# A change to a kernel

A Trainium2 kernel in raw Bass. Each change is traced through the code before it is run; then its result is given, and at the end why.

## The inputs

From the reference program:

~~~python
D_MODEL = 2048
BATCH = 1
SEQ = 256
DEPTH = 2
N_A_LAYERS = DEPTH // 2
N_B_LAYERS = DEPTH - N_A_LAYERS
BLOCK_Q = 128
EPS = 1e-6
SB_HEADS = 16
SB_HEAD_DIM = D_MODEL // SB_HEADS
MLA_HEADS = 16
QK_NOPE = 128
QK_ROPE = 64
V_HEAD = 128
Q_LORA = 512
KV_LORA = 512
ROPE_BASE = 10000.0
PEER_HEADS = 8
N_KEYS = 128
N_EXPERTS = N_KEYS * N_KEYS
PEER_TOPK = 16
PEER_KEY_DIM = 256
PEER_HALF = PEER_KEY_DIM // 2
PEER_CHUNK = 128
kernel_name = 'hybrid_yoco_stickbreak_mla_peer'
_drawn_inputs = setup_inputs
def setup_inputs(seed: int = 0) -> dict:
    key = jax.random.key(seed)
    ks = jax.random.split(key, 24)
    def nrm(k, shape, scale):
        return jax.random.normal(k, shape, jnp.float32) * scale
    def gain(k, shape):
        return 1.0 + 0.01 * jax.random.normal(k, shape, jnp.float32)
    x = jax.random.normal(ks[0], (BATCH, SEQ, D_MODEL), jnp.float32)
    offsets = jax.random.randint(ks[1], (BATCH, 1), 0, 1024, dtype=jnp.int32)
    positions = (jnp.arange(SEQ, dtype=jnp.int32)[None, :] + offsets).astype(jnp.int32)
    return {
        'x': x,
        'positions': positions,
        'sb_norm_g': gain(ks[2], (N_A_LAYERS, D_MODEL)),
        'sb_w_qkv': nrm(ks[3], (N_A_LAYERS, D_MODEL, 3 * SB_HEADS * SB_HEAD_DIM), D_MODEL ** -0.5),
        'sb_w_o': nrm(ks[4], (N_A_LAYERS, SB_HEADS * SB_HEAD_DIM, D_MODEL), (SB_HEADS * SB_HEAD_DIM) ** -0.5),
        'kv_norm_g': gain(ks[5], (D_MODEL,)),
        'mla_w_dkv': nrm(ks[6], (D_MODEL, KV_LORA + QK_ROPE), D_MODEL ** -0.5),
        'mla_kv_latent_g': gain(ks[7], (KV_LORA,)),
        'mla_w_ukv': nrm(ks[8], (KV_LORA, MLA_HEADS * (QK_NOPE + V_HEAD)), KV_LORA ** -0.5),
        'mla_norm_g': gain(ks[9], (N_B_LAYERS, D_MODEL)),
        'mla_w_dq': nrm(ks[10], (N_B_LAYERS, D_MODEL, Q_LORA), D_MODEL ** -0.5),
        'mla_q_latent_g': gain(ks[11], (N_B_LAYERS, Q_LORA)),
        'mla_w_uq': nrm(ks[12], (N_B_LAYERS, Q_LORA, MLA_HEADS * (QK_NOPE + QK_ROPE)), Q_LORA ** -0.5),
        'mla_w_o': nrm(ks[13], (N_B_LAYERS, MLA_HEADS * V_HEAD, D_MODEL), (MLA_HEADS * V_HEAD) ** -0.5),
        'peer_norm_g': gain(ks[14], (DEPTH, D_MODEL)),
        'peer_w_q': nrm(ks[15], (DEPTH, D_MODEL, PEER_HEADS * PEER_KEY_DIM), D_MODEL ** -0.5),
        'peer_keys_1': nrm(ks[16], (DEPTH, PEER_HEADS, N_KEYS, PEER_HALF), PEER_HALF ** -0.5),
        'peer_keys_2': nrm(ks[17], (DEPTH, PEER_HEADS, N_KEYS, PEER_HALF), PEER_HALF ** -0.5),
        'peer_u': nrm(ks[18], (DEPTH, N_EXPERTS, D_MODEL), D_MODEL ** -0.5),
        'peer_v': nrm(ks[19], (DEPTH, N_EXPERTS, D_MODEL), PEER_HEADS ** -0.5),
        'final_norm_g': gain(ks[20], (D_MODEL,)),
    }
def setup_inputs(seed=0):
    import zlib
    import numpy as np
    out = dict(_drawn_inputs(seed))
    spreads = {}
    factors = {'kv_norm_g': 7.324,
     'mla_kv_latent_g': 7.757,
     'mla_norm_g': 8.0,
     'mla_q_latent_g': 8.0,
     'final_norm_g': 5.738}
    for name, (base, spread) in spreads.items():
        noise = np.random.default_rng([zlib.crc32(name.encode()), seed]).standard_normal(out[name].shape)
        drawn = base * np.exp(spread * noise) if base else spread * noise
        out[name] = __import__('jax').numpy.asarray(drawn.astype(out[name].dtype))
    for name, factor in factors.items():
        out[name] = (out[name] * factor).astype(out[name].dtype)
    return out
~~~

## The kernel

This version passes the check below. Parts that the changes do not touch are left out, as marked.

~~~python
from contextlib import ExitStack
import numpy as np
import concourse.bass as bass
from concourse import mybir
F32 = mybir.dt.float32
F32R = mybir.dt.float32r
U32 = mybir.dt.uint32
I32 = mybir.dt.int32
F16 = mybir.dt.float16
BF16 = mybir.dt.bfloat16
ALU = mybir.AluOpType
ACT = mybir.ActivationFunctionType
AX = mybir.AxisListType
P = 128
D = 2048
S = 256
NC_TOK = S // P
KT = D // P
HEADS = 16
# ... lines 20 to 32 left out
TILES = NKEYS
GROUP = 4
# ... lines 35 to 37 left out
STAGED = 2 * GROUP
# ... lines 39 to 61 left out
PHASE_UNITS = [("qk", 32), ("v", 16), ("wo", 16), ("wq0", 16), ("peer0", 2 * TILES),
               ("c", 4), ("rope", 1), ("dq", 4), ("kn", 4), ("uqr", 2), ("uqn", 4), ("mv", 4),
               ("mwo", 16), ("wq1", 16), ("peer1", 2 * TILES)]
PHASE_A = [("qk", 32), ("stick", 16), ("wq0", 16), ("peer0", TILES), ("kr", 1), ("ct", 2),
# ... lines 66 to 76 left out
A0, _ = starts(PHASE_A)
# ... lines 78 to 123 left out
        self.engine, self.semaphore, self.count = engine, semaphore, 0
    def do(self, instruction):
        instruction.then_inc(self.semaphore, 1)
        self.count += 1
    def sync(self):
        self.engine.wait_ge(self.semaphore, self.count)
def build_program(nc, x, x_t, positions, stream, keys, gains, final_g, inv_freq, out):
    with ExitStack() as ctx:
        def sem(name):
            return ctx.enter_context(nc.semaphore(name))
        def sb(name, shape, dt=F32):
            return ctx.enter_context(nc.sbuf_tensor(name, shape, dt))
# ... lines 136 to 163 left out
        qk_t = place("qk_t", 0, [P, 2 * HEADS, S])
# ... lines 165 to 184 left out
        rope_v = place("rope_v", 81, [P, 8 * HALF_ROPE])
        c_tok = place("c_tok", 84.5, [P, NC_TOK, LORA])
        kr_tok = place("kr_tok", 89, [P, NC_TOK, 2 * ROPE])
        kr_raw = place("kr_raw", 90, [ROPE, S])
        kr_t = place("kr_t", 89, [P, 2, S])
        ml_p = place("ml_p", 72, [P, 3, LIVE])
        ml_pt = place("ml_pt", 76.5, [P, ML_TURNED, LIVE])
        ml_stat = place("ml_stat", 88.5, [P, 3, 8])
        keys_sb = place("keys_sb", 0, [P, 2 * PEER_HEADS, NKEYS])
        pq_t = place("pq_t", 48, [P, 2 * PEER_HEADS, S])
        top_v = place("top_v", 10, [P, NC_TOK, PEER_HEADS, 2, TOPK])
        top_i = place("top_i", 12, [P, NC_TOK, PEER_HEADS, 2, TOPK], U32)
        top_f = place("top_f", 14, [P, NC_TOK, PEER_HEADS, 2, TOPK])
        cut = place("cut", 16, [P, NC_TOK, NKEYS])
        cand = place("cand", 17, [P, NC_TOK, TOPK * TOPK])
        cand_cut = place("cand_cut", 19, [P, NC_TOK, TOPK * TOPK])
        sel_v = place("sel_v", 21, [P, NC_TOK, PEER_HEADS, TOPK])
        sel_p = place("sel_p", 22, [P, NC_TOK, PEER_HEADS, TOPK], U32)
        pos_u = place("pos_u", 23, [P, 2, NC_TOK * P], U32)
        pos_f = place("pos_f", 25, [P, 2, NC_TOK * P])
        sel_f = place("sel_f", 27, [P, 3, NC_TOK, P])
        soft = place("soft", 30, [P, 4, NC_TOK * PEER_HEADS])
        match = place("match", 32, [P, TOPK, NC_TOK * P])
        expert = place("expert", 48, [P, NC_TOK, P])
        place_u = place("place_u", 50, [P, NC_TOK, P], U32)
        gate = place("gate", 52, [P, NC_TOK, P])
        zeros = [place(f"zeros{k}", at, [P, GROUP, S]) for k, at in enumerate((60, 73))]
        stage = place("stage", 83, [P, STAGED, S])
        acts = [place(f"acts{i}", 4 * i, [P, GROUP, S]) for i in range(2)]
        w_part = [place(f"w_part{i}", 8 + 4 * i, [P, GROUP, S]) for i in range(2)]
        wa = [place(f"wa{i}", 16 + 8 * i, [P, GROUP, 2, S], F32R) for i in range(2)]
        gain_row = place("gain_row", 0, [P, D])
        xt_in = place("xt_in", 72, [P, KT, S])
        row_junk = [place(f"row_junk{c}", 32 + 20 * c, [P, D]) for c in range(NC_TOK)]
        pos_i = place("pos_i", 40, [P, NC_TOK], I32)
        ang = place("ang", 41, [P, 6, NC_TOK * HALF_ROPE])
        invf = place("invf", 44, [P, HALF_ROPE])
        pos_f32 = place("pos_f32", 45, [P, NC_TOK])
        bank = [ctx.enter_context(nc.psum_tensor(f"bank{i}", [P, 512], F32)) for i in range(8)]
# ... lines 224 to 229 stand in the diff
        ps_out = [[bank[6], bank[7], bank[4], bank[5]], [bank[2], bank[3], bank[0], bank[1]]]
        w_dram = [nc.dram_tensor(f"w_rows{k}", (NKEYS, P, S), F32, kind="Internal").ap() for k in range(2)]
        a_dram = [nc.dram_tensor(f"act_rows{k}", (GROUPS, P, GROUP * S), F32, kind="Internal").ap() for k in range(2)]
        boot = sem("boot")
        gains_in = sem("gains_in")
        xt_landed = [sem(f"xt_landed{i}") for i in range(XT_PIECES)]
        xt_ready = sem("xt_ready")
        inv_ready = sem("inv_ready")
        inv_diag_ready = sem("inv_diag_ready")
        heads_scaled = sem("heads_scaled")
        x_in = [sem(f"x_in{c}") for c in range(NC_TOK)]
        consts = sem("consts")
        raw_in = [sem(f"raw_in{i}") for i in range(RAW_SLOTS)]
        hi_ready = [sem(f"hi_ready{i}") for i in range(HALF_SLOTS)]
        lo_ready = [sem(f"lo_ready{i}") for i in range(HALF_SLOTS)]
        used = [sem(f"used{i}") for i in range(HALF_SLOTS)]
        a_full, a_free = sem("a_full"), sem("a_free")
        b_full, b_free = sem("b_full"), sem("b_free")
        c_full, c_free = sem("c_full"), sem("c_free")
        dve_step = sem("dve_step")
        act_step = sem("act_step")
        stds = sem("stds")
        xn_ready = sem("xn_ready")
        gain_hi = sem("gain_hi")
        angles = sem("angles")
        trig = sem("trig")
        st_log = sem("st_log")
        st_soft = sem("st_soft")
        st_args = sem("st_args")
        st_exp = sem("st_exp")
        ot_hi = sem("ot_hi")
        o_full, o_free = sem("o_full"), sem("o_free")
        kr_ready = sem("kr_ready")
        rope_scaled = sem("rope_scaled")
        qr_ready = sem("qr_ready")
        qr_full = sem("qr_full")
        qr_copied = sem("qr_copied")
        mv_half = sem("mv_half")
        ml_max = sem("ml_max")
# ... lines 269 to 294 left out
        GRANTED = 2
# ... lines 296 to 350 left out
        def _(pool):
# ... lines 352 to 356 left out
            pool.affine_select(out=ident[:], in_=ident[:], compare_op=ALU.not_equal, fill=1.0, base=0,
                               pattern=[[-1, P]], channel_multiplier=1).then_inc(consts, 1)
            pool.wait_ge(consts, 5)
            pool.affine_select(out=neg_upper[:], in_=neg_upper[:], compare_op=ALU.is_ge, fill=NEG, base=0,
                               pattern=[[-1, P]], channel_multiplier=1).then_inc(consts, 1)
            for b in (0, 2):
                pool.affine_select(out=not_below[:, b, :], in_=not_below[:, b, :], compare_op=ALU.is_gt, fill=NEG,
                                   base=0, pattern=[[-1, P]], channel_multiplier=1).then_inc(consts, 1)
            pool.tensor_copy(ident_b[:], ident[:]).then_inc(consts, 1)
            pool.iota(token[:], pattern=[[P, NC_TOK]], base=0, channel_multiplier=1,
# ... lines 367 to 377 left out
            def scatter(layer):
# ... lines 379 to 381 left out
                for h in range(PEER_HEADS):
                    if h >= 1:
                        pool.wait_ge(scattered[h - 1], 16 * NC_TOK * TOPK * (layer + 1))
                    for c in range(NC_TOK):
                        for k in range(TOPK * h, TOPK * (h + 1)):
                            pool.indirect_dma_start(
                                rows, bass.IndirectOffsetOnAxis(ap=place_u[:, c, k:k + 1], axis=0), gate[:, c, k:k + 1],
                                None, compute_op=ALU.add).then_inc(scattered[h], 16)
# ... lines 390 to 398 left out
        def _(act):
# ... lines 400 to 448 left out
            def gains_hi(banks, first, full, fills, k_tiles, col, dst):
                for f in range(k_tiles // 2):
                    act.wait_ge(full, fills + f + 1)
                    for k in range(2):
                        kt = 2 * f + k
                        ins = act.activation(dst[:, kt, 0, :], banks[(first + f) % 2][:, k * S:(k + 1) * S], ACT.Copy,
                                             scale=gain_t[:, col + kt:col + kt + 1])
                    ins.then_inc(gain_hi, 1)
            def copy_heads(dst, h, idx, n, j):
                (_, s, k) = list(halves(n))[j]
                act.wait_ge(used[s], k + 1)
                act.activation(dst[:, h:h + 2, :].rearrange("p h t -> p (h t)"), ps_a[idx % 2][:],
                               ACT.Copy).then_inc(a_free, 1)
# ... lines 462 to 466 left out
            def squares(b_first, q):
                if q == QUARTERS - 2:
                    act.preload_act_table_set("sqrt_and_others")
                act.wait_ge(b_free, GRANTED + b_first + q + 1)
# ... lines 471 to 494 left out
            def store_acts(layer, g):
                act.wait_ge(gelu_done, layer * TILES + GROUP * (g + 1))
                at = GROUP * (g % 2)
                act.dma_start(a_dram[layer][g], stage[:, at:at + GROUP, :].rearrange("p h t -> p (h t)")).then_inc(
# ... lines 499 to 509 left out
            def peer(layer):
                base, out0 = U0[f"peer{layer}"], U0[f"peer{layer}"] + TILES
                a0 = A0[f"peer{layer}"]
                def gelu(t):
                    act.wait_ge(a_free, GRANTED + a0 + t + 1)
                    st = stage[:, t % STAGED, :]
# ... lines 516 to 522 left out
                for j in range(TILES):
                    split_hi(base + j + LEAD)
# ... lines 525 to 584 left out
            for i in range(STEPS):
# ... lines 586 to 591 left out
                if i < HEADS:
                    tmp = st_l[:, i % 2, :]
                    act.wait_ge(a_free, GRANTED + A0["stick"] + i + 1)
# ... lines 595 to 644 left out
            root_mean_square(lambda c: ps_b[B0["c"] % 2][c][:], lambda c: c_tok[:, c, :], LORA, 4,
                             lambda c: stat[:, 12 + c:13 + c])
            split_range(U0["rope"] + LEAD, U0["dq"] + 2 + LEAD)
            gains_hi(ps_a, A0["ct"], a_full, AF0["ct"], LT, G_LKV, c_t)
# ... lines 649 to 651 left out
            root_mean_square(lambda c: ps_b[B0["dq"] % 2][c][:], lambda c: c_tok[:, c, :], LORA, 8,
                             lambda c: stat[:, 12 + c:13 + c])
            for n in range(4):
                for j in range(2):
                    if (n, j) == (1, 1):
                        gains_hi(ps_c, C0["cqt"], c_full, C0["cqt"], LT, G_LQ, cq_t)
                    copy_heads(kn_t, 4 * n + 2 * j, A0["kn"] + 2 * n + j, U0["kn"] + n, j)
# ... lines 659 to 661 left out
            for j in range(2):
                copy_heads(qn_t, 2 * j, A0["uqn"] + j, U0["uqn"], j)
                split_hi(U0["uqn"] + LEAD, parts=(j,))
            def latent_hi(h):
                act.wait_ge(mo_full, h + 1)
                act.activation(ot_t[:, 0, h, :], ps_a[h % 2][:, 0:S], ACT.Copy).then_inc(mo_hi, 1)
            for s in range(ML_SLOTS):
# ... lines 669 to 676 left out
                if j == 0 and 1 <= nb <= 4:
                    unit_done(act, n - 1)
                    act.activation(mv_tok[:, 1, 512 * (nb - 1):512 * nb], ps_b[0][1][:], ACT.Copy).then_inc(mv_half, 1)
# ... lines 680 to 698 left out
                    act.activation(ml_pt[:, h % ML_TURNED, :], ps_turned[h % 2][:, 0:LIVE],
                                   ACT.Copy).then_inc(ml_copied, 1)
                if n < U0["mv"]:
                    q = n - U0["uqn"]
                    copy_heads(qn_t, 4 * q + 2 * j, A0["uqn"] + 2 * q + j, n, j)
                split_hi(n + LEAD, parts=(j,))
            output_product("mwo", "rows_p1", G_P1, begun=3)
            routing(1)
            peer(1)
            for c in range(NC_TOK):
                for q in range(QUARTERS):
                    at = slice(512 * q, 512 * (q + 1))
                    act.wait_ge(v_added, 2 * QUARTERS + c * QUARTERS + q + 1)
                    steps.do(act.activation(xn[:, c, at], x_res[:, c, at], ACT.Square,
                                            accum_out=square_parts[:, c, q:q + 1]))
                steps.sync()
                steps.do(act.activation(act_t[:, 0, 0, 0:QUARTERS], square_parts[:, c, :], ACT.Copy,
                                        accum_out=stat[:, c:c + 1]))
                steps.sync()
                act.activation(stat[:, c:c + 1], stat[:, c:c + 1], ACT.Sqrt, bias=eps_t[:, 0:1],
                               scale=1.0 / D).then_inc(stds, 1)
        @block.vector
        def _(dve):
            steps = Steps(dve, dve_step)
            def split_lo(n0, parts=(0, 1)):
                for j, s, k in halves(n0):
                    if not gpsimd_takes(n0, s) and n0 < N_UNITS and j in parts:
                        dve.wait_ge(hi_ready[s], k + 1)
                        half = raw[:, n0 % RAW_SLOTS, j * HALF:(j + 1) * HALF]
                        pieces = gain_pieces(n0, j)
                        if pieces is None:
                            dve.tensor_tensor(lo[:, s, :], half, hi[:, s, :].bitcast(F32),
                                              ALU.subtract).then_inc(lo_ready[s], 1)
                        else:
                            for col, at in pieces:
                                ins = dve.scalar_tensor_tensor(
                                    out=lo[:, s, at], in0=half[:, at], scalar=gain_t[:, col:col + 1],
                                    in1=hi[:, s, at].bitcast(F32), op0=ALU.mult, op1=ALU.subtract)
                            ins.then_inc(lo_ready[s], 1)
# ... lines 738 to 746 stand in the diff
                dve.wait_ge(stds, k + 1)
                inv = stat[:, col + 2:col + 2 + NC_TOK]
                steps.do(dve.reciprocal(inv, stat[:, col:col + NC_TOK]))
                steps.sync()
                for c in range(NC_TOK):
                    ins = dve.tensor_scalar(dst(c), rows(c), stat[:, col + 2 + c:col + 3 + c], None, ALU.mult)
                ins.then_inc(done, 1)
            def inverse(k):
                dve.wait_ge(stds, k + 1)
                dve.reciprocal(stat[:, 2:2 + NC_TOK], stat[:, 0:NC_TOK]).then_inc(inv_ready, 1)
            def spread_inverse(n):
                dve.wait_ge(inv_ready, n)
                for c in range(NC_TOK):
                    ins = dve.tensor_scalar(inv_diag[:, c, :], ident[:], stat[:, 2 + c:3 + c], None, ALU.mult)
                ins.then_inc(inv_diag_ready, 1)
            def inverse_row(phase):
                idx = C0[phase]
                dve.wait_ge(c_full, idx + 1)
                dve.tensor_copy(inv_row[:], ps_c[idx % 2][:, 0:S]).then_inc(c_free, 1)
                dve.wait_ge(c_free, GRANTED + idx + 1)
            def xt_lo(f):
                gain_count[0] += 1
                dve.wait_ge(gain_hi, gain_count[0])
                for kt in (2 * f, 2 * f + 1):
                    ins = dve.scalar_tensor_tensor(
                        out=act_t[:, kt, 1, :], in0=xt_in[:, kt, :], scalar=gain_t[:, G_SB + kt:G_SB + kt + 1],
                        in1=act_t[:, kt, 0, :].bitcast(F32), op0=ALU.mult, op1=ALU.subtract)
                ins.then_inc(xt_ready, 1)
            def rows_lo(phase, f, col):
                idx = C0[phase] + f
                gain_count[0] += 1
                dve.wait_ge(gain_hi, gain_count[0])
                if col is None:
                    dve.tensor_tensor(act_t[:, 2 * f:2 * f + 2, 1, :],
                                      ps_c[idx % 2][:].rearrange("p (k t) -> p k t", k=2),
                                      act_t[:, 2 * f:2 * f + 2, 0, :].bitcast(F32), ALU.subtract).then_inc(c_free, 1)
                    return
                for k in range(2):
                    kt = 2 * f + k
# ... lines 786 to 791 left out
            def gains_lo(banks, first, freed, k_tiles, col, dst):
                for f in range(k_tiles // 2):
                    gain_count[0] += 1
                    dve.wait_ge(gain_hi, gain_count[0])
                    for k in range(2):
                        kt = 2 * f + k
                        ins = dve.scalar_tensor_tensor(
                            out=dst[:, kt, 1, :], in0=banks[(first + f) % 2][:, k * S:(k + 1) * S],
                            scalar=gain_t[:, col + kt:col + kt + 1], in1=dst[:, kt, 0, :].bitcast(F32),
                            op0=ALU.mult, op1=ALU.subtract)
                    ins.then_inc(freed, 1)
            def copy_half_block(dst, col, last):
                unit_done(dve, last)
                dve.tensor_copy(dst[:, 0, col:col + 512], ps_b[0][0][:]).then_inc(b_free, 1)
            def scale_block(idx, dst, col, last):
                unit_done(dve, last)
                for c in range(NC_TOK):
                    ins = dve.tensor_scalar(dst[:, c, col:col + 512], ps_b[idx % 2][c][:], stat[:, 2 + c:3 + c], None,
                                            ALU.mult)
                ins.then_inc(b_free, 1)
            def add_block(idx, col, last):
                unit_done(dve, last)
                for c in range(NC_TOK):
                    r = x_res[:, c, col:col + 512]
                    ins = dve.tensor_tensor(r, r, ps_b[idx % 2][c][:], ALU.add)
# ... lines 817 to 830 left out
            def rotate_key(src, dst):
# ... lines 832 to 834 left out
                one, two = src[:, :, 0:HALF_ROPE], src[:, :, HALF_ROPE:ROPE]
                for x_, y_, where, op in ((one, two, 0, ALU.subtract), (two, one, HALF_ROPE, ALU.add)):
# ... lines 837 to 842 left out
                for c in range(NC_TOK):
                    ins = dve.tensor_scalar(dst[:, c, :].rearrange("p (w f) -> p w f", w=2),
# ... lines 845 to 848 left out
            def rotate(src, dst, c, heads):
# ... lines 850 to 853 left out
                one, two = src[:, :, 0:HALF_ROPE], src[:, :, HALF_ROPE:ROPE]
                for x_, y_, where, op in ((one, two, 0, ALU.subtract), (two, one, HALF_ROPE, ALU.add)):
# ... lines 856 to 858 left out
                    steps.do(dve.tensor_tensor(dst[:, :, where:where + HALF_ROPE], u, v, op))
                    steps.sync()
            def top16(src, values, indices, cut_at, released=None):
                for c in range(NC_TOK):
                    steps.do(dve.max(values(c)[:, 0:8], src(c)))
                steps.sync()
                for c in range(NC_TOK):
                    steps.do(dve.match_replace(cut_at(c), values(c)[:, 0:8], src(c), -3e38))
                for c in range(NC_TOK):
                    ins = dve.max_index(indices(c)[:, 0:8], values(c)[:, 0:8], src(c))
# ... lines 869 to 878 left out
            def route_unit(layer, u):
# ... lines 880 to 888 left out
                for c in range(NC_TOK):
                    steps.do(dve.tensor_tensor(
                        cand[:, c, :].rearrange("p (a b) -> p a b", a=TOPK),
                        top_v[:, c, h, 0, :].unsqueeze(2).to_broadcast([P, TOPK, TOPK]),
                        top_v[:, c, h, 1, :].unsqueeze(1).to_broadcast([P, TOPK, TOPK]), ALU.add))
# ... lines 894 to 897 left out
            def start_decoding(layer):
                steps.sync()
                dve.wait_ge(c_free, GRANTED + C0[f"wq{layer}"] + 2 * PEER_HEADS)
# ... lines 901 to 922 left out
            def sum_places(w, c):
                steps.sync()
                steps.do(dve.tensor_reduce(sel_f[:, w, c, :],
                                           match[:, :, c * P:(c + 1) * P].rearrange("p k s -> p s k"), AX.X, ALU.add))
            def finish_softmax(layer):
# ... lines 928 to 931 left out
                for c in range(NC_TOK):
                    steps.do(dve.scalar_tensor_tensor(out=expert[:, c, :], in0=sel_f[:, 0, c, :], scalar=float(NKEYS),
                                                      in1=sel_f[:, 1, c, :], op0=ALU.mult, op1=ALU.add))
                steps.do(dve.tensor_reduce(soft[:, 0, 0:n], e, AX.X, ALU.add))
                steps.sync()
                steps.do(dve.reciprocal(soft[:, 1, 0:n], soft[:, 0, 0:n]))
                steps.sync()
                for c in range(NC_TOK):
                    dve.tensor_scalar(place_u[:, c, :], expert[:, c, :], float(S), token[:, c:c + 1], ALU.mult, ALU.add)
                dve.tensor_tensor(gate[:].rearrange("p c (h k) -> p (c h) k", k=TOPK), e,
                                  soft[:, 1, 0:n].unsqueeze(2).to_broadcast([P, n, TOPK]), ALU.mult).then_inc(sel_ready, 1)
            def route_step(layer, i):
                n, r = divmod(i - ROUTE_AT, 3)
                if 0 <= n < PEER_HEADS:
                    if r < 2:
                        route_unit(layer, 2 * n + r)
                    else:
                        route_pairs(n)
                n = i - DECODE_AT
                if n == 0:
                    start_decoding(layer)
                elif 1 <= n <= 12:
                    w, r = divmod(n - 1, 6)
                    if r < 4:
                        decode(w, 4 * r, 4 * r + 4)
                    else:
                        sum_places(w, r - 4)
                elif n == 13:
                    finish_softmax(layer)
            def peer(layer):
                base, out0 = U0[f"peer{layer}"], U0[f"peer{layer}"] + TILES
                a0 = A0[f"peer{layer}"]
                def weigh(g):
                    dve.wait_ge(aw_in[g % 2], 32 * (layer * (GROUPS // 2) + g // 2 + 1))
                    dve.tensor_tensor(acts[g % 2][:], acts[g % 2][:], w_part[g % 2][:], ALU.mult).then_inc(weighted, 1)
                def coefficients_lo(g):
                    dve.wait_ge(wa_hi, layer * GROUPS + g + 1)
                    dve.tensor_tensor(wa[g % 2][:, :, 1, :], acts[g % 2][:], wa[g % 2][:, :, 0, :].bitcast(F32),
                                      ALU.subtract).then_inc(wa_lo, 1)
                def sum_tile(t):
                    unit_done(dve, base + t)
                    g = t // GROUP
# ... lines 974 to 980 stand in the diff
                        if i == 0:
                            weigh(g + 1)
                        elif i == 2:
                            coefficients_lo(g + 1)
                for j in range(TILES):
                    split_lo(base + j + LEAD)
                    sum_tile(j)
                    route_step(layer, 2 * PEER_HEADS + j)
                    if j >= TILES - GROUP:
                        prepare(j - TILES)
                for t in range(TILES):
                    if t < TILES - (1 if layer else LEAD):
                        split_lo(out0 + t + LEAD)
                    prepare(t)
                if layer == 1:
                    for c in range(NC_TOK):
                        dve.wait_ge(rows_done, c + 1)
                        for q in range(QUARTERS):
                            r = x_res[:, c, 512 * q:512 * (q + 1)]
                            dve.tensor_tensor(r, r, ps_out[c][q][:], ALU.add).then_inc(v_added, 1)
                    return
            def add_columns(q):
                if q % 2 == 0:
                    dve.wait_ge(cols_done, q // 2 + 1)
                else:
                    _, s, k = list(halves(U0["peer0"] + 2 * TILES - 1))[q // 2]
                    dve.wait_ge(used[s], k + 1)
                for c in range(NC_TOK):
                    r = x_res[:, c, 512 * q:512 * (q + 1)]
                    dve.tensor_tensor(r, r, ps_out[c][q][:], ALU.add).then_inc(v_added, 1)
            def routing(layer):
                w0, a0 = U0[f"wq{layer}"], A0[f"wq{layer}"]
                for u in range(2 * PEER_HEADS):
                    if u == 0:
                        inverse(5 if layer else 1)
                        spread_inverse(4 if layer else 2)
                    split_lo(w0 + u + LEAD)
                    unit_done(dve, w0 + u)
                    sum_halves(pq_t[:, u, :], a0 + u)
                    if u == 1:
                        inverse_row(f"inv_p{layer}")
                    route_step(layer, u)
            for s in (a_free, b_free, c_free):
                dve.sem_inc(s, GRANTED)
            dve.memset(eps_t[:], EPS).then_inc(dve_consts, 1)
            for f in range(KT // 2):
                xt_lo(f)
                if f == 1:
                    split_lo(0)
            split_lo(1)
            def rope_angles(turn_of):
                if turn_of == 0:
                    dve.wait_ge(boot, 32)
                    steps.do(dve.tensor_copy(pos_f32[:], pos_i[:]))
                    steps.sync()
                    for c in range(NC_TOK):
                        steps.do(dve.tensor_scalar(ang[:, 0, c * HALF_ROPE:(c + 1) * HALF_ROPE], invf[:],
                                                   pos_f32[:, c:c + 1], None, ALU.mult))
                    steps.sync()
                shift, where = ((0.0, 4), (0.25, 5))[turn_of]
                steps.do(dve.tensor_scalar(ang[:, 1, :], ang[:, 0, :], 1.0 / (2 * np.pi), shift, ALU.mult, ALU.add))
                steps.sync()
                steps.do(dve.tensor_scalar(ang[:, 1, :], ang[:, 1, :], ROUND, ROUND, ALU.add, ALU.subtract))
                steps.sync()
                src = ang[:, 0, :]
                for n, part in enumerate(TWO_PI_PARTS):
                    dst = ang[:, 2 + n % 2, :]
                    steps.do(dve.scalar_tensor_tensor(out=dst, in0=ang[:, 1, :], scalar=-part, in1=src,
                                                      op0=ALU.mult, op1=ALU.add))
                    steps.sync()
                    src = dst
                steps.do(dve.tensor_scalar(ang[:, where, :], src, 2 * np.pi * shift, None, ALU.add))
                steps.sync()
                steps.do(dve.tensor_scalar(ang[:, where, :], ang[:, where, :], PI_BELOW, -PI_BELOW, ALU.min, ALU.max))
                steps.sync()
                if turn_of == 1:
                    dve.sem_inc(angles, 1)
            for h in range(2 * HEADS):
                split_lo(h + LEAD)
                unit_done(dve, h)
# ... lines 1061 to 1067 stand in the diff
                    spread_inverse(1)
                    inverse_row("inv_sb")
                    dve.wait_ge(a_free, GRANTED + A0["qk"] + UNSCALED)
                    for g in range(UNSCALED):
                        dve.tensor_tensor(qk_t[:, g, :], qk_t[:, g, :], inv_row[:], ALU.mult).then_inc(heads_scaled, 1)
                if h in (ANGLES_AT, ANGLES_AT + 2):
                    rope_angles((h - ANGLES_AT) // 2)
            dve.wait_ge(trig, 2)
            dve.wait_ge(zeroed[0], 16 * ZERO_STORES)
            def head_lo(h):
                dve.wait_ge(ot_hi, h + 1)
                dve.tensor_tensor(ot_t[:, 1, h, :], ps_head[:, 0:S], ot_t[:, 0, h, :].bitcast(F32),
                                  ALU.subtract).then_inc(o_free, 1)
            for i in range(STEPS):
                n = U0["v"] + i
                if head_at_start(i) is not None:
                    head_lo(head_at_start(i))
                if i % 4 == 0 and 0 < i <= HEADS:
                    nb = i // 4 - 1
                    scale_block(B0["v"] + nb, v_tok, 512 * nb, n - 1)
                sp_, arg = st_sp[:, i % 3, :], st_arg[:, i % 3, :]
                if i < HEADS:
                    ps = ps_a[(A0["stick"] + i) % 2][:, 0:LIVE]
                    dve.wait_ge(a_full, AF0["stick"] + i + 1)
                    if i >= 3:
                        dve.wait_ge(st_exp, i - 2)
                    dve.scalar_tensor_tensor(out=arg, in0=ps, scalar=SB_SCALE,
                                             in1=not_below[:].rearrange("p b q -> p (b q)"), op0=ALU.mult,
                                             op1=ALU.add).then_inc(a_free, 1)
                    dve.wait_ge(a_free, GRANTED + A0["stick"] + i + 1)
                    steps.do(dve.tensor_scalar(sp_, arg, 0.0, None, ALU.max))
                split_lo(n + LEAD, parts=(0,))
                if head_at_middle(i) is not None:
                    head_lo(head_at_middle(i))
                if i < HEADS:
                    steps.sync()
                    dve.wait_ge(st_log, i + 1)
                    tmp = st_l[:, i % 2, :]
                    for lo_col, hi_col in ((0, P), (P, LIVE)):
                        back = slice(hi_col - 1, lo_col - 1 if lo_col else None, -1)
                        ins = dve.tensor_tensor_scan(sp_[:, back], sp_[:, back], tmp[:, back], 0.0, ALU.add, ALU.add)
# ... lines 1109 to 1150 left out
            scale_rows(3, lambda c: ps_b[c_idx % 2][c][:], lambda c: c_tok[:, c, :], 4, xn_ready)
# ... lines 1152 to 1155 left out
            dve.tensor_reduce(kr_raw[:], ps_a[A0["kr"] % 2][0:ROPE, :].rearrange("p (w t) -> p t w", w=2), AX.X,
                              ALU.add).then_inc(a_free, 1)
            split_lo(U0["dq"] + LEAD)
            split_lo(U0["dq"] + 1 + LEAD)
            gains_lo(ps_a, A0["ct"], a_free, LT, G_LKV, c_t)
# ... lines 1161 to 1166 left out
            scale_rows(4, lambda c: ps_b[d_idx % 2][c][:], lambda c: c_tok[:, c, :], 8, xn_ready)
# ... lines 1168 to 1181 left out
            for nb in range(2):
# ... lines 1183 to 1185 left out
                for c in range(NC_TOK):
                    rotate(ps_b[idx % 2][c][:].rearrange("p (h f) -> p h f", f=ROPE),
# ... lines 1188 to 1191 left out
            def latent_lo(h):
                dve.wait_ge(mo_hi, h + 1)
                dve.tensor_tensor(ot_t[:, 1, h, :], ps_a[h % 2][:, 0:S], ot_t[:, 0, h, :].bitcast(F32),
                                  ALU.subtract).then_inc(mo_free, 1)
            for s in range(ML_SLOTS):
# ... lines 1197 to 1202 left out
                if h is not None:
                    ps, m_ = ps_c[h % 2], ml_stat[:, h % 3, :]
                    dve.wait_ge(ml_scored, h + 1)
                    steps.do(dve.tensor_reduce(m_[:, 0:1], ps[:, 0:P], AX.X, ALU.max))
                    steps.do(dve.tensor_reduce(m_[:, 1:2], ps[:, P:LIVE], AX.X, ALU.max))
# ... lines 1208 to 1235 left out
        def _(pe):
# ... lines 1237 to 1253 left out
            def weights_by_features(n0, ps, middle=None, rows=None):
                for j in range(2):
                    if j and middle:
                        middle()
                    feature_half(n0, j, ps, j == 0, rows)
            def unit_a(n0, idx, middle=None, rows=None):
                pe.wait_ge(a_free, idx + 1)
                weights_by_features(n0, ps_a[idx % 2], middle, rows)
            def tokens_by_columns(n0, pair, act, kt0, kt_end, width=512, k_tiles=2, middle=None):
                for j, s, k in halves(n0):
                    pe.wait_ge(lo_ready[s], k + 1)
                    if middle:
                        middle(j)
# ... lines 1267 to 1276 left out
            def block_b(n0, idx, act, n_units, middle=lambda u, j: None):
                pe.wait_ge(b_free, idx + 1)
                for u in range(n_units):
                    tokens_by_columns(n0 + u, ps_b[idx % 2], act, 4 * u, 4 * n_units, middle=lambda j: middle(u, j))
# ... lines 1281 to 1300 left out
            def turn_block(phase, b_phase, q):
                pe.wait_ge(b_free, GRANTED + B0[b_phase] + q + 1)
# ... lines 1303 to 1311 left out
            def output_product(phase, rows_phase, first_block=lambda u, j: None):
                for q in range(QUARTERS):
                    def middle(u, j):
# ... lines 1315 to 1318 left out
                    block_b(U0[phase] + 4 * q, B0[phase] + q, by_head, 4, middle)
            def head_products(n0, a0, act, middle=lambda j: None):
                for j, s, k in halves(n0):
                    pe.wait_ge(lo_ready[s], k + 1)
                    middle(j)
                    idx = a0 + j
                    pe.wait_ge(a_free, idx + 1)
                    for m in range(2):
                        o = ps_a[idx % 2][:, m * S:(m + 1) * S]
# ... lines 1328 to 1339 left out
            def keys_product(layer, u):
                idx = C0[f"wq{layer}"] + u
                pe.wait_ge(a_free, GRANTED + A0[f"wq{layer}"] + u + 1)
# ... lines 1343 to 1351 left out
            def routing(layer):
                rows_phase, b_phase = f"rows_p{layer}", "mwo" if layer else "wo"
                n0, a0 = U0[f"wq{layer}"], A0[f"wq{layer}"]
                for j in range(2):
                    for i in range(2):
                        if j == 0:
                            pe.wait_ge(a_free, a0 + i + 1)
                        feature_half(n0 + i, j, ps_a[(a0 + i) % 2], i == 0,
                                     (c_free, GRANTED + C0[rows_phase]) if i == 0 else None)
# ... lines 1361 to 1363 left out
                for i in range(2, 2 * PEER_HEADS):
                    u = key_unit(i)
                    middle = (lambda u=u: keys_product(layer, u)) if u is not None else None
                    unit_a(n0 + i, a0 + i, middle=middle)
            def turn_kv(f):
                pe.wait_ge(v_added, 2 * (f // 2 + 1))
                if f == 1:
                    pe.wait_ge(v_added, 2 * NC_TOK)
                turn_x("rows_kv", f)
            def last_columns(out0):
                tiles = (TILES - 2, TILES - 1)
                for q in range(QUARTERS):
                    j, at = q // 2, slice(512 * (q % 2), 512 * (q % 2 + 1))
                    for t in tiles:
                        g, i = divmod(t, GROUP)
                        _, s, k = list(halves(out0 + t))[j]
                        pe.wait_ge(lo_ready[s], k + 1)
                        for c in range(NC_TOK):
                            a_hi, a_lo = (wa[g % 2][:, i, w, c * P:(c + 1) * P] for w in range(2))
                            o = ps_out[c][q][:]
                            mm(o, a_hi, hi[:, s, at], start=False, stop=False)
                            mm(o, a_hi, lo[:, s, at], start=False, stop=False)
                            ins = mm(o, a_lo, hi[:, s, at], start=False, stop=(t == TILES - 1))
                        if q % 2 == 1:
                            ins.then_inc(used[s], 1)
                        elif t == TILES - 1:
                            ins.then_inc(cols_done, 1)
                        if (q, t) == (QUARTERS - 1, TILES - 2):
                            turn_kv(3)
                    if q == 1:
                        turn_kv(0)
                    elif q == 2:
                        turn_kv(1)
                        turn_kv(2)
            def peer(layer):
                base, out0 = U0[f"peer{layer}"], U0[f"peer{layer}"] + TILES
                a0 = A0[f"peer{layer}"]
                def out_unit(t):
                    g, i = divmod(t, GROUP)
                    if i == 0:
                        pe.wait_ge(wa_lo, layer * GROUPS + g + 1)
                    first, last = t == 0, t == TILES - 1
# ... lines 1406 to 1412 stand in the diff
                            for o, at in cols:
                                mm(o[:], a_hi, hi[:, s, at], start=first, stop=False)
                            for o, at in cols:
                                mm(o[:], a_hi, lo[:, s, at], start=False, stop=False)
                            for o, at in cols:
                                ins = mm(o[:], a_lo, hi[:, s, at], start=False, stop=last)
                        ins.then_inc(used[s], 1)
                for j in range(TILES):
# ... lines 1421 to 1427 stand in the diff
                    g, i = divmod(t, GROUP)
                    for j, s, k in halves(out0 + t):
                        pe.wait_ge(lo_ready[s], k + 1)
                    for c in range(NC_TOK):
                        a_hi, a_lo = (wa[g % 2][:, i, w, c * P:(c + 1) * P] for w in range(2))
                        for j, s, k in halves(out0 + t):
                            cols = [(ps_out[c][2 * j + q], slice(512 * q, 512 * (q + 1))) for q in range(2)]
                            for o, at in cols:
                                mm(o[:], a_hi, hi[:, s, at], start=False, stop=False)
                            for o, at in cols:
                                mm(o[:], a_hi, lo[:, s, at], start=False, stop=False)
                            for o, at in cols:
                                ins = mm(o[:], a_lo, hi[:, s, at], start=False, stop=True)
                        ins.then_inc(rows_done, 1)
                if layer == 0:
                    for t in range(TILES - 2):
                        out_unit(t)
                    last_columns(out0)
                    return
                for t in range(TILES - 1):
                    out_unit(t)
                last_unit()
            for h in range(2 * HEADS):
                middle = None
                if h == UNSCALED:
                    pe.wait_ge(consts, N_CONSTS)
                    middle = lambda: spread_inverse("inv_sb", 1)
                unit_a(h, A0["qk"] + h, middle=middle, rows=(xt_ready, 0) if h == 0 else None)
            def scores(h):
                idx = A0["stick"] + h
                if h == 0:
                    pe.wait_ge(heads_scaled, UNSCALED)
                    pe.wait_ge(a_free, GRANTED + A0["qk"] + 2 * HEADS)
                pe.wait_ge(a_free, idx + 1)
                qh, kh = qk_t[:, h, :], qk_t[:, HEADS + h, :]
                mm(ps_a[idx % 2][:, 0:P], qh[:, 0:P], kh[:, 0:P], start=True, stop=True)
                mm(ps_a[idx % 2][:, P:LIVE], qh[:, P:S], kh, start=True, stop=True).then_inc(a_full, 1)
            def turn_weights(g):
                pe.wait_ge(c_free, GRANTED + C0["stick"] + g)
                pe.wait_ge(st_exp, g + 1)
# ... lines 1468 to 1471 left out
            def head_out(h):
                pe.wait_ge(b_free, GRANTED + B0["v"] + h // 4 + 1)
                pe.wait_ge(c_free, GRANTED + C0["stick"] + h + 1)
# ... lines 1475 to 1499 left out
            def kv_rows(u, j):
# ... lines 1501 to 1503 left out
                pe.wait_ge(c_free, GRANTED + C0["rows_kv"] + f + 1)
            block_b(U0["c"], B0["c"], by_k_tile(act_t), 4, kv_rows)
            n, idx = U0["rope"], A0["kr"]
            (_, s0, k0), (_, s1, k1) = halves(n)
            ps = ps_a[idx % 2]
            pe.wait_ge(a_free, idx + 1)
# ... lines 1510 to 1520 left out
            def turn_rope():
                idx = C0["krk"]
                pe.wait_ge(c_free, idx + 1)
                pe.wait_ge(a_free, GRANTED + A0["kr"] + 1)
# ... lines 1525 to 1528 left out
            def latent_rows(u, j):
                if (u, j) == (2, 0):
                    pe.wait_ge(xn_ready, 1)
                    turn_rows(c_tok, LT, A0["ct"], ps_a, a_free, a_full)
# ... lines 1533 to 1535 left out
            pe.wait_ge(a_free, GRANTED + A0["kn"])
# ... lines 1537 to 1543 left out
            for n in range(4):
                head_products(U0["kn"] + n, A0["kn"] + 2 * n, c_t, lambda j: key_turns(n, j))
            pe.wait_ge(c_free, GRANTED + C0["cqt"] + 2)
            for nb in range(2):
                block_b(U0["uqr"] + nb, B0["uqr"] + nb, by_k_tile(cq_t), 1)
            def latent_scores(h):
                pe.wait_ge(a_free, GRANTED + A0["uqn"] + h // 2 + 1)
# ... lines 1551 to 1570 left out
            def latent_out(h):
                if h == 0:
                    pe.wait_ge(a_free, GRANTED + A0["uqn"] + 8)
                if h >= 2:
                    pe.wait_ge(mo_free, h - 1)
                pe.wait_ge(b_free, GRANTED + B0["mv"] + h // 4 + 1)
                pe.wait_ge(mv_half, h // 4 + 1)
                pe.wait_ge(ml_copied, h + 1)
                head_outputs(ps_a[h % 2], mo_full, h, mv_tok, ml_pt[:, h % ML_TURNED, :])
            def latent_slot(s):
                if s >= ML_SLOTS:
                    return
                if s == ML_LAG:
                    pe.wait_ge(b_free, GRANTED + B0["uqr"] + 2)
# ... lines 1585 to 1595 left out
            for n in range(4):
                head_products(U0["uqn"] + n, A0["uqn"] + 2 * n, cq_t,
                              lambda j: latent_slot(2 * (n - 1) + j) if n > 0 else None)
            for nb in range(4):
                n, idx = U0["mv"] + nb, B0["mv"] + nb
                def value_slot(j):
                    latent_slot(2 * (n - U0["uqn"] - 1) + j)
                    if j == 0:
                        pe.wait_ge(b_free, GRANTED + idx)
                        if nb > 0:
                            pe.wait_ge(mv_half, nb)
                tokens_by_columns(n, ps_b[0], by_k_tile(c_t), 0, 4, middle=value_slot)
            def first_latent_outputs(u, j):
                latent_slot(2 * (U0["mwo"] + u - U0["uqn"] - 1) + j)
                if j == 0 and u == 0:
                    pe.wait_ge(b_free, GRANTED + B0["mwo"])
# ... lines 1612 to 1628 left out
def kernel(**inputs):
# ... lines 1630 to 1638 left out
    parts = {
        "qk": unit_features(qkv[:, :2 * D]), "v": unit_columns(qkv[:, 2 * D:]), "wo": unit_columns(a["sb_w_o"][0]),
# ... lines 1641 to 1647 left out
    for name, count in PHASE_UNITS:
        dst = stream[U0[name]:U0[name] + count]
        if name in parts:
            dst[:] = parts[name]
        else:
            layer = int(name[-1])
            unit_experts(dst, a["peer_u"][layer], a["peer_v"][layer])
# ... lines 1655 to 1672 left out
~~~

## The check

Each version is built for the chip and then run in the instruction-level simulator with its race detector on. The run must end, and the outputs must be finite and agree with the reference within bounds. A version can fail by a data race, a semaphore race, a deadlock, NaN or inf, wrong values, a read of memory that it has not written, or a refusal by the build. The simulator fills memory that was never written with NaN and refuses most reads of bytes that still belong to an earlier tile. The race detector takes semaphore waits and drains, with what follows from them, as order. Queue order serves between TensorE's matmuls and transposes, except in the row-tile case below; on another engine it does not order a compute instruction's write after an earlier compute instruction's read, whatever the distance. It also counts as data races, when nothing orders them, two engines on one PSUM bank and 32-partition quadrant, reads included; two matmuls from different row tiles of one tiling mode into one bank and quadrant; and two Pool instructions in which different Q7 cores both read or both write the same 16 partitions, the cores being counted from each operand's start partition. A wait on an engine's compute instruction covers its earlier compute instructions. Most reads of SBUF or PSUM bytes last written under another tensor's name are refused, padding included.

## Change 1, to the kernel above

~~~diff
--- before.py
+++ after.py
@@ -224,6 +224,7 @@
         ps_a = bank[0:2]
         ps_b = [bank[2:4], bank[4:6]]
         ps_c = bank[6:8]
+        ps_hidden = bank[0:4]
         ps_sums, ps_head = bank[6], bank[7]
         ps_turned = bank[4:6]
         ps_rope = bank[2:6]
@@ -738,9 +739,9 @@
             def sum_halves(dst, idx):
                 dve.tensor_reduce(dst, ps_a[idx % 2][:].rearrange("p (w t) -> p t w", w=2), AX.X,
                                   ALU.add).then_inc(a_free, 1)
-            def scaled_sum(dst, idx, sums):
+            def scaled_sum(dst, idx, sums, src):
                 total = sums[idx % 2][:, 0:S]
-                steps.do(dve.tensor_reduce(total, ps_a[idx % 2][:].rearrange("p (w t) -> p t w", w=2), AX.X, ALU.add))
+                steps.do(dve.tensor_reduce(total, src[:].rearrange("p (w t) -> p t w", w=2), AX.X, ALU.add))
                 steps.sync()
                 dve.tensor_tensor(dst, total, inv_row[:], ALU.mult).then_inc(a_free, 1)
             def scale_rows(k, rows, dst, col, done):
@@ -974,7 +975,7 @@
                     uses = layer * (GROUPS // 2) + g // 2
                     if t % GROUP == 0 and uses > 0:
                         dve.wait_ge(a_stored[g % 2], 16 * uses)
-                    scaled_sum(stage[:, t % STAGED, :], a0 + t, ps_b[1])
+                    scaled_sum(stage[:, t % STAGED, :], a0 + t, ps_b[1], ps_hidden[t % 4])
                 def prepare(t):
                     g, i = divmod(t, GROUP)
                     if g + 1 < GROUPS:
@@ -1061,7 +1062,7 @@
                 if h < UNSCALED:
                     sum_halves(qk_t[:, h, :], A0["qk"] + h)
                 else:
-                    scaled_sum(qk_t[:, h, :], A0["qk"] + h, ps_b[1])
+                    scaled_sum(qk_t[:, h, :], A0["qk"] + h, ps_b[1], ps_a[(A0["qk"] + h) % 2])
                 if h == UNSCALED - 1:
                     dve.wait_ge(consts, N_CONSTS)
                     inverse(0)
@@ -1406,7 +1407,7 @@
                     for j, s, k in halves(out0 + t):
                         pe.wait_ge(lo_ready[s], k + 1)
                         for c in range(NC_TOK):
-                            if t == 0 and j == 1 and c == 0:
+                            if t == 0 and j == 0 and c == 1:
                                 pe.wait_ge(a_free, GRANTED + a0 + TILES)
                             a_hi, a_lo = (wa[g % 2][:, i, w, c * P:(c + 1) * P] for w in range(2))
                             cols = [(ps_out[c][2 * j + q], slice(512 * q, 512 * (q + 1))) for q in range(2)]
@@ -1421,7 +1422,8 @@
                     u, middle = key_unit(2 * PEER_HEADS + j), None
                     if u is not None:
                         middle = lambda u=u: keys_product(layer, u)
-                    unit_a(base + j, a0 + j, middle=middle)
+                    pe.wait_ge(a_free, a0 + j + 1 if j < 4 else GRANTED + a0 + j - 4 + 1)
+                    weights_by_features(base + j, ps_hidden[j % 4], middle)
                 pe.wait_ge(c_free, GRANTED + C0[f"wq{layer}"] + 2 * PEER_HEADS)
                 def last_unit():
                     t = TILES - 1
~~~

### Trace

1. Hunks in order.
 - `ps_hidden = bank[0:4]`: a new name over banks 0 to 3, which are also `ps_a` (0, 1) and `ps_b[0]` (2, 3).
 - `scaled_sum` takes its source as `src`. Totals still go to `sums[idx % 2]`, banks 4 and 5.
 - `sum_tile` on VectorE passes `ps_hidden[t % 4]`.
 - The qk phase passes `ps_a[(A0["qk"] + h) % 2]`.
 - `out_unit`: the `a_free` wait at t == 0 moves from (j 1, c 0) to (j 0, c 1).
 - The hidden loop on TensorE: `unit_a` is replaced by an `a_free` wait with two formulas and a write to `ps_hidden[j % 4]`.

2. Names and operands. `ps_hidden` is four existing fp32 tensors of [P, 512], so no space is added. `tensor_reduce` reads one PSUM operand and writes PSUM in fp32, as before. The following `tensor_tensor` has `total` in PSUM and `inv_row` in SBUF, so one PSUM input. These are legal. In the qk phase `src` is the same expression that stood inside the function, so nothing changes there.

3. What `a_free` means. `dve.sem_inc(s, GRANTED)` puts 2 in first, then each unit's reader adds 1 in unit order. So `a_free >= v` means that v - 2 units, numbers 0 to v - 3, are released. The old wait `idx + 1` in `unit_a` releases units up to idx - 2, and bank `idx % 2` was last used by idx - 2. That matched whatever the parity of idx.

4. Steady part, j >= 4. The wait is `GRANTED + a0 + j - 4 + 1`, so units up to a0 + j - 4 are released. Unit j writes bank j % 4, whose previous hidden user is j - 4.
 - j = 4: value a0 + 3, unit a0 released, bank 0 free of hidden unit 0.
 - j = 64: unit a0 + 60 released, bank 0.
 - j = 127: unit a0 + 123 released, bank 3.
 The reader uses `t % 4` for the same unit, after `unit_done(dve, base + t)`. The pair agrees.

5. The moved wait. At t = 0, j = 0, c = 0 the outputs are `ps_out[0][0:2]`, banks 6 and 7, covered by the `c_free` wait after the loop. Next comes c = 1 with `ps_out[1][0:2]`, banks 2 and 3, which are hidden banks now. The wait `GRANTED + a0 + TILES` stands just before it and covers all 128 sums. Banks 4, 5 (totals) and 0, 1 are written later, at j = 1, so they are covered too. Can it hang? The sums 0 to 127 need the hidden units, which TensorE issued earlier, and VectorE's group 0 `weigh` and `coefficients_lo` are already demanded by the `wa_lo` wait. No new cycle shows.

6. First use of banks 2 and 3, at j = 2 and j = 3. The waits are a0 + 3 and a0 + 4, so units a0 and a0 + 1 are released by VectorE. Earlier readers of `ps_b[0]` in the printed code are `add_block` on VectorE for `wo` or `mwo`, ahead of the routing on that queue, and the ACT copy of `ps_b[0][1]`, followed by `mv_half` waits on TensorE. A wait on VectorE's later increment covers its earlier reads. This holds.

7. First use of banks 0 and 1 in layer 0. From `PHASE_A`, `A0["peer0"]` = 32 + 16 + 16 = 64.
 - j = 0: wait 65, 63 releases, units 0 to 62. Bank 0 was last used by unit 62 (even). Covered.
 - j = 1: wait 66, units 0 to 63. Bank 1 was last used by 63. Covered.
 Here a0 is even, so `j % 4` and `(a0 + j) % 2` agree for j = 0 and 1.

8. The same for layer 1: is a0 even there as well? After peer0 the count is 64 + 128 = 192. `("kr", 1), ("ct", 2)` give 195. The rest of `PHASE_A` is left out, but the printed uses of `a_free` fix sizes: `A0["kn"] + 2 * n + j` over four n and two j gives 8, `GRANTED + A0["uqn"] + 8` gives 8, and `A0["wq1"] + u` over `2 * PEER_HEADS` gives 16. The other latent work on `ps_a` counts with `mo_full` and `mo_free` instead, and the block phases count with `b_free`. So `A0["wq1"]` = 195 + 16 = 211 and `A0["peer1"]` = 227, odd, unless an unseen entry adds an odd count. No printed line suggests one.

9. Run layer 1 with a0 = 227. The last query unit, i = 15, has idx 226 and goes to `ps_a[226 % 2]`, bank 0. VectorE reads it through `sum_halves(pq_t[:, u, :], a0 + u)` at u = 15, and that is the 227th release, bringing `a_free` to 229.
 Hidden unit j = 0 goes to `ps_hidden[0]`, also bank 0, after `pe.wait_ge(a_free, 228)`. That is 226 releases, units 0 to 225. Unit 226 is not among them. The old code put this unit in `ps_a[227 % 2]`, bank 1, last used by 225, for which 228 was exact.
 For j = 1 the wait is 229, so unit 226 is released; bank 1 is covered. Only j = 0 is short, by one.

10. Could another wait order that read before the write?
 - `feature_half(base, 0, ...)` depends on the halves of unit base = w0 + 16. Any of them that VectorE makes come in `split_lo(w0 + u + LEAD)`, at u = 16 - LEAD. The output loop's bound `TILES - (1 if layer else LEAD)` and the lookahead calls point to LEAD >= 1, so this split comes before `sum_halves` of u = 15 on VectorE's queue. `lo_ready` therefore does not cover it. Halves taken by GpSimd wait for `hi_ready`, not for that sum.
 - `keys_product` waits for `a_free` of its unit u, but it runs as `middle`, only when j of the halves is 1; the first half of hidden unit 0 has been written by then. In unit 15 the product cannot wait for unit 15's own sum.
 - `unit_done(dve, w0 + 15)` orders TensorE before VectorE, the opposite direction.
 The bodies of `feature_half`, `key_unit` and ACT's `routing` are left out; the printed lines give no ordering.

11. What follows. Once unit 226 ends, VectorE starts reading bank 0, and TensorE, with weights split ahead, may issue the first matmul of hidden unit 0 into bank 0. The Trainium skill's PSUM page says that a TensorE write and a VectorE read of one bank and quadrant at once is a collision, not arbitrated by the hardware, and that a semaphore must guard the bank. Besides the collision, the overwrite could replace `pq_t` sums of the last query unit. The race detector sees an unordered write and read first, before wrong values can matter.

12. Weighing. The steady ring, the moved wait and layer 0 come out right. Layer 1's entry mixes parity-based and absolute bank numbering with a start wait that fits only an even a0; the counts give 227. The forecast is a data race on bank 0 between VectorE's sum of the last `wq1` unit and TensorE's first `peer1` hidden unit. The uncertainty left is an unseen odd entry in `PHASE_A` or an unseen wait.

Verdict before the run: it fails with a data race (chance of passing: 11 in 100).

### Result

The version failed with a data race.

~~~text
PsumBankConflict: PSUM bank conflict (core 0): DVE READ(bank0) and the earlier PE WRITE(bank0) both use PSUM bank 0, partitions 0-31, and nothing orders them: the earlier instruction is PE instruction #11649 and engine DVE is only synchronized with PE instructions through #11630.
Prior Instruction I-27975 :  PE Matmult out=[dt.float32@bank0_set:[[512, 128], [1, 256]]] in=[dt.float32r@act_t_set+5120:[[8192, 128], [1, 256]], dt.float32r@lo_set+3328:[[4096, 128], [1, 128]]] start_tensor_calc=False stop_tensor_calc=False tile_size=(128, 128) tile_position=(0, 0) 
Current Instruction I-12725 : DVE TensorReduce wait:S[used1]>=196 out=[dt.float32@pq_t_79_set+3840:[[4096, 128], [1, 256]]] in=[dt.float32@bank0_set:[[512, 128], [1, 256], [256, 2]]] op=AluOpType.add axis=AxisListType.X  update:S[a_free]++1
~~~

## Trying a fix

Step 9 found it. The reader of bank0 into pq_t+3840 (15 × 256) is the sum of query unit 15, idx 226; the PE write is hidden unit 0 of peer1, sent there by `ps_hidden[j % 4]`. Indexing by `a0 + j` keeps the parity that the wait assumes.

~~~diff
--- before.py
+++ after.py
@@ -976,5 +976,5 @@
                     if t % GROUP == 0 and uses > 0:
                         dve.wait_ge(a_stored[g % 2], 16 * uses)
-                    scaled_sum(stage[:, t % STAGED, :], a0 + t, ps_b[1], ps_hidden[t % 4])
+                    scaled_sum(stage[:, t % STAGED, :], a0 + t, ps_b[1], ps_hidden[(a0 + t) % 4])
                 def prepare(t):
                     g, i = divmod(t, GROUP)
@@ -1424,5 +1424,5 @@
                         middle = lambda u=u: keys_product(layer, u)
                     pe.wait_ge(a_free, a0 + j + 1 if j < 4 else GRANTED + a0 + j - 4 + 1)
-                    weights_by_features(base + j, ps_hidden[j % 4], middle)
+                    weights_by_features(base + j, ps_hidden[(a0 + j) % 4], middle)
                 pe.wait_ge(c_free, GRANTED + C0[f"wq{layer}"] + 2 * PEER_HEADS)
                 def last_unit():
~~~

With a0 = 227 the order is banks 3, 0, 1, 2. Unit 227 avoids bank 0; unit 228 takes it after wait 229, which covers 226. Layer 0 is unchanged, no wait is added, and reuse stays four units apart. The new risk is bank 3 at wait 228: the `mwo` additions precede those VectorE releases, so only an unseen reader of bank 3 could race. Chance of passing: 90 in 100.

The patched version passed the check.

The pass confirms that reader and writer, moved together to the ring index `(a0 + t) % 4` and `(a0 + j) % 4`, leave no unordered pair for the detector; it was not run on a chip. The fault is cured, with no added wait and nothing given up. The try's 227, and so the order 3, 0, 1, 2, rests on left-out entries of `PHASE_A`; the parity argument holds for any `a0`.

## Why change 1 failed

A start wait of `idx + 1` releases units up to idx - 2, so its bank must not be the one that unit idx - 1 used. `unit_a` did that with `ps_a[idx % 2]`, whatever the base; the local index breaks it for an odd `a0`. A chip would be harmed (not run): the PSUM page says such a collision is not arbitrated, raises an error and spoils reads, and the matmul can overwrite sums not yet read.

The trace in hindsight. Step 9 decided it, and its arithmetic holds for a base of 227, as do the sizes 64, 192 and 195 and the waits of step 4. The sizes 211 and 227 rest on entries of `PHASE_A` that are left out; the message settles only that they are odd. Step 6's list of readers is not complete: the printed `scale_block(B0["v"] + nb, ...)`, `copy_half_block` and, before layer 1, `add_columns` read banks of `ps_b[0]` too, earlier on VectorE's queue, so the same waits cover them. ACT's `root_mean_square` over `ps_b[B0["c"] % 2]` and `ps_b[B0["dq"] % 2]` may read them as well, since those indices are not printed. In the patched version bank 3 likely comes first in layer 1, at j = 0; its wait still follows the `mwo` additions on VectorE's queue. Step 8 leaned on an unseen part of `PHASE_A`; query unit 15 read from bank 0 settles that `a0` is odd, since an even one would put it in bank 1. Step 10 guessed LEAD and could not see `feature_half`, `key_unit` and ACT's `routing`; the missing order in the message settles that none of them closed the gap.

To carry over. When a two-bank ring chosen by a global index becomes a wider ring, or is chosen by a local index, check the first trips of every call against the last user of each bank, for every remainder of the base by the ring sizes, because a wait that matched the old bank choice may fall one release short.
